# A change to a kernel

A Trainium2 kernel in Tile. Each change is traced through the code before it is run; then its result is given, and at the end why.

## The inputs

From the reference program:

~~~python
D_MODEL = 1024
BATCH = 1
SEQ = 1024
DEPTH = 2
HEAD_DIM = 64
N_HEADS = D_MODEL // HEAD_DIM
INNER = N_HEADS * HEAD_DIM
ROT_DIM = HEAD_DIM // 4
ROPE_THETA = 500000.0
DSWA_GROUPS = ((128, 1), (512, 4), (2048, 16))
N_GROUPS = len(DSWA_GROUPS)
BLOCK = 128
N_MIXERS = 2
EPS = 1e-6
FOX_IN = 4 * INNER + N_HEADS
DSW_IN = 3 * N_GROUPS * INNER + INNER
kernel_name = "fox_dilated_swa_gated_hybrid"
_drawn_inputs = setup_inputs
def setup_inputs(seed: int = 0) -> dict:
    key = jax.random.key(seed)
    ks = jax.random.split(key, 13)
    n_fox = (DEPTH + 1) // N_MIXERS
    n_dsw = DEPTH // N_MIXERS
    f32 = jnp.float32
    x = jax.random.normal(ks[0], (BATCH, SEQ, D_MODEL), f32)
    offset = jax.random.randint(ks[1], (BATCH, 1), 0, 4096, dtype=jnp.int32)
    positions = offset + jnp.arange(SEQ, dtype=jnp.int32)[None, :]
    norm_g = 1.0 + 0.02 * jax.random.normal(ks[2], (DEPTH, D_MODEL), f32)
    fox_w_in = jax.random.normal(ks[3], (n_fox, D_MODEL, FOX_IN), f32) * D_MODEL ** -0.5
    fox_b_f = jax.random.uniform(ks[4], (n_fox, N_HEADS), f32, minval=1.0, maxval=4.0)
    fox_q_norm = 1.0 + 0.02 * jax.random.normal(ks[5], (n_fox, HEAD_DIM), f32)
    fox_k_norm = 1.0 + 0.02 * jax.random.normal(ks[6], (n_fox, HEAD_DIM), f32)
    fox_w_out = jax.random.normal(ks[7], (n_fox, INNER, D_MODEL), f32) * (2 * INNER) ** -0.5
    dsw_w_in = jax.random.normal(ks[8], (n_dsw, D_MODEL, DSW_IN), f32) * D_MODEL ** -0.5
    dsw_q_norm = 1.0 + 0.02 * jax.random.normal(ks[9], (n_dsw, N_GROUPS, HEAD_DIM), f32)
    dsw_k_norm = 1.0 + 0.02 * jax.random.normal(ks[10], (n_dsw, N_GROUPS, HEAD_DIM), f32)
    dsw_w_out = jax.random.normal(ks[11], (n_dsw, INNER, D_MODEL), f32) * (2 * INNER) ** -0.5
    return {"x": x, "positions": positions, "norm_g": norm_g,
            "fox_w_in": fox_w_in, "fox_b_f": fox_b_f, "fox_q_norm": fox_q_norm,
            "fox_k_norm": fox_k_norm, "fox_w_out": fox_w_out,
            "dsw_w_in": dsw_w_in, "dsw_q_norm": dsw_q_norm, "dsw_k_norm": dsw_k_norm,
            "dsw_w_out": dsw_w_out}
def setup_inputs(seed=0):
    import zlib
    import numpy as np
    out = dict(_drawn_inputs(seed))
    spreads = {}
    factors = {'norm_g': 8.0, 'fox_q_norm': 8.0, 'fox_k_norm': 8.0, 'dsw_q_norm': 8.0, 'dsw_k_norm': 8.0}
    for name, (base, spread) in spreads.items():
        noise = np.random.default_rng([zlib.crc32(name.encode()), seed]).standard_normal(out[name].shape)
        drawn = base * np.exp(spread * noise) if base else spread * noise
        out[name] = __import__('jax').numpy.asarray(drawn.astype(out[name].dtype))
    for name, factor in factors.items():
        out[name] = (out[name] * factor).astype(out[name].dtype)
    return out
~~~

## The kernel

This version passes the check below. Parts that the changes do not touch are left out, as marked.

~~~python
import heapq
from contextlib import ExitStack
import numpy as np
import concourse.bass as bass
import concourse.tile as tile
from concourse import mybir
from concourse.masks import make_identity
from concourse._compat import with_exitstack
F32 = mybir.dt.float32
F32R = mybir.dt.float32r
F16 = mybir.dt.float16
BF16 = mybir.dt.bfloat16
I32 = mybir.dt.int32
AF = mybir.ActivationFunctionType
ALU = mybir.AluOpType
AX = mybir.AxisListType
PSUM = bass.MemoryType.PSUM
DRAM = bass.MemoryType.DRAM
P = 128
D = 1024
S = 1024
KT = D // P
NT = S // P
NH = 16
HD = 64
NHP = NH // 2
ROT = HD // 4
NG = 3
EPS = 1e-6
THETA = 500000.0
# ... lines 31 to 36 stand in the diff
    if g == 0:
        return slice(t * P, (t + 1) * P, 1)
    if g == 1:
        z, b = t // 2, t % 2
        return slice(z + 512 * b, z + 512 * b + 4 * 127 + 1, 4)
    return slice(t, t + 8 * 127 + 1, 8)
def tile_cols(g, t):
    if g < 2:
        return slice(t * P, (t + 1) * P, 1)
    a = 2 * P * (t % 4) + t // 4
    return slice(a, a + 2 * 127 + 1, 2)
class Flow:
    def __init__(self):
        self.now = self.seq = 0
        self.heap = []
    def at(self, slot, fn):
        heapq.heappush(self.heap, (slot, self.seq, fn))
        self.seq += 1
# ... lines 55 to 62 left out
def trunk(ctx, tc, ins, out, cfg):
# ... lines 64 to 67 left out
    norm_g, gains, b_f = ins["norm_g"], ins["gains"], ins["b_f"]
    w_fox, w_dsw = ins["w_fox"], ins["w_dsw"]
    w_fgate, w_fo, w_gate, w_do = ([ins[f"{n}{i}"] for i in range(3)] for n in ("w_fgate", "w_fo", "w_gate", "w_do"))
    def pool(name, bufs, space=None):
# ... lines 72 to 74 left out
    const = pool("const", 1)
    w_p = pool("w", 1)
    sb = pool("sb", 2)
    sm = pool("sm", 4)
    ps_pj = pool("ps_pj", 3, PSUM)
    ps_s = pool("ps_s", 3, PSUM)
    ps_o = pool("ps_o", 2, PSUM)
    dram = pool("dram", 1, DRAM)
    flow = Flow()
    layer = {}
    def next_layer(bufs):
# ... lines 86 to 88 left out
        layer["cm"] = tc.tile_pool(name="layer", bufs=1)
        layer["pool"] = layer["cm"].__enter__()
    def lay(shape, dtype, name, tag):
        return layer["pool"].tile(shape, dtype, name=name, tag=tag, bufs=layer["bufs"][tag])
    next_layer(cfg["l1"])
    y_d = dram.tile([S, D], F32, name="y_d")
    x1_d = dram.tile([D, S], F32, name="x1_d")
    xn_d = dram.tile([D, S], F32, name="xn_d")
    xm_d = dram.tile([D, S], F32, name="xm_d")
    c_d = dram.tile([NH, S], F32, name="c_d")
    gs_d = dram.tile([S, D], F32, name="gs_d")
    og_d = dram.tile([2, NHP, S, 132], F32, name="og_d")
    ident = const.tile([P, P], F32, name="ident")
    make_identity(nc, ident)
    band = const.tile([P, 2 * P], F32, name="band")
    nc.gpsimd.memset(band, 0.0)
    nc.gpsimd.affine_select(band, band, [[-1, 2 * P]], ALU.is_ge, NEG, base=P, channel_multiplier=1)
    nc.gpsimd.affine_select(band, band, [[1, 2 * P]], ALU.is_ge, NEG, base=0, channel_multiplier=-1)
    tri = band[:, P:]
    ident_b = const.tile([P, P], BF16, name="ident_b")
# ... lines 109 to 115 stand in the diff
    ek = const.tile([P, 4], F32, name="ek")
    iek = const.tile([P, 4], F32, name="iek")
    def pow2_floor(dst, src):
        nc.vector.tensor_single_scalar(dst.bitcast(I32), src.bitcast(I32), 0x7F800000, ALU.bitwise_and)
    def gain_tables():
        gb = lay([P, 4, 2, HD], F32, name="gb", tag="ga")
        nc.sync.dma_start(gb, gains.partition_broadcast(P))
        nc.vector.scalar_tensor_tensor(gr[:, :, 1], gb[:, :, 0], HD ** -0.5, gb[:, :, 1], ALU.mult, ALU.mult)
        nc.vector.memset(gr[:, :, 0], 1.0)
        nc.vector.tensor_reduce(ek, gb[:, :, 1, :ROT], AX.X, ALU.max, apply_absolute_value=True)
        pow2_floor(ek, ek)
        nc.vector.tensor_scalar(ek, ek, 2.0 ** -60, 2.0 ** 60, ALU.max, ALU.min)
        nc.vector.reciprocal(iek, ek)
# ... lines 129 to 140 left out
    def rotary_tables():
# ... lines 142 to 147 left out
        ang, hi, rnd, acc, tmp = (rt[:, i] for i in range(5))
        lo = ang
# ... lines 150 to 152 left out
        inv = 1.0 / (2.0 * np.pi)
# ... lines 154 to 164 left out
        nc.vector.scalar_tensor_tensor(acc, hi, c3, acc, ALU.mult, ALU.add)
        for src, cc in ((lo, c1), (hi, c2), (hi, c1)):
            nc.vector.tensor_scalar(tmp, src, cc, None, ALU.mult)
# ... lines 168 to 170 left out
        tp = float(np.nextafter(np.float32(2.0 * np.pi), np.float32(0)))
        nc.scalar.activation(sn[:, :, half:], acc, AF.Sin, scale=tp)
        nc.scalar.activation(sn[:, :, :half], acc, AF.Sin, scale=-tp)
        nc.vector.tensor_scalar(acc, acc, 0.25, None, ALU.add)
        wrap(acc)
        nc.scalar.activation(cs[:, :, :half], acc, AF.Sin, scale=tp)
        nc.vector.tensor_copy(cs[:, :, half:], cs[:, :, :half])
        exp_tables()
# ... lines 179 to 184 stand in the diff
    peak = const.tile([P, 2, 3 * NT], F32, name="peak")
    ones_f = sb.tile([P, P], F32, name="ones_f", tag="n2k", bufs=cfg["nb"])
# ... lines 187 to 198 stand in the diff
            ws = ps_s.tile([P, 512], F32, name="ws", tag="s")[:, :n]
# ... lines 200 to 263 stand in the diff
        for k in range(KT):
            for i, (a, j) in enumerate(((xh, 0), (xh, 1), (xl, 0))):
                nc.tensor.matmul(ps[:, :n], a[:, k, cols], w.slab(k, j), start=(k == 0 and i == 0), stop=(k == KT - 1 and i == 2))
            if k % 2:
                flow.tick()
        return ps
    def project_t(h, w, done):
        under["ps"] = None
        n = w.n // P
        todo = []
        for b in range(2):
            ms = [[m] for m in range(n)] if h else [list(range(n))]
            for mm in ms:
                for ks in [range(KT)] if h else [range(4), range(4, KT - 1), range(KT - 1, KT)]:
                    todo.extend((b, m, k) for m in mm for k in ks)
        s0 = flow.now
        ps = {}
        for i, (b, m, k) in enumerate(todo):
            if h == 0:
                assert all((t, (k > 3) + (k > 6)) in turned for t in range(4 * b, 4 * b + 4)), (b, k, turned)
            if k == 0:
                ps[m] = ps_pj.tile([P, 512], F32, name="pj", tag="pj")
            for x, (j, a) in enumerate(((0, yh), (0, yl), (1, yh))):
                nc.tensor.matmul(ps[m], w.slab(k, j)[:, m * P : (m + 1) * P], a[:, k, 512 * b : 512 * (b + 1)], start=(k == 0 and x == 0), stop=(k == KT - 1 and x == 2))
            if k == KT - 1:
                done(b, PARTS[h][0] // P + m, ps[m])
            while (flow.now - s0) * len(todo) < 4 * NT * (i + 1):
                flow.tick()
    def transpose_rows(row, k0, n, t, layer):
        pt = ps_s.tile([P, 512], F32, name="pt", tag="s")
        for j in range(n):
            nc.tensor.transpose(pt[:, j * P : (j + 1) * P], row[:, j * P : (j + 1) * P], ident)
        pv = pt[:, : n * P].rearrange("p (k s) -> p k s", k=n)
        dh = yh[:, k0 : k0 + n, t * P : (t + 1) * P]
        c = sy[:, layer : layer + 1]
        with tc.high_priority(cfg["ph_"]):
            nc.scalar.activation(dh, pv, AF.Copy, scale=c)
            nc.vector.scalar_tensor_tensor(yl[:, k0 : k0 + n, t * P : (t + 1) * P], pv, c, dh, ALU.mult, ALU.subtract)
    def inv_sqrt(y, v, n, a):
        nc.scalar.activation(y, v, AF.Ln)
        nc.scalar.activation(y, y, AF.Exp, scale=-0.5)
# ... lines 305 to 324 stand in the diff
    def y_scale_end(layer):
        c = sy[:, layer : layer + 1]
        nc.vector.tensor_mul(c, c, low[:, layer : layer + 1])
    def heads_begin():
# ... lines 329 to 335 stand in the diff
            ps[:, : 4 * HD].rearrange("p (a b d) -> p a b d", a=2, b=2),
            gr[:, gi].unsqueeze(2).broadcast_to([P, 2, 2, HD]),
        )
        nc.scalar.activation(sq[:, t % 2], ps[:, : 4 * HD], AF.Square)
        if t % 2:
# ... lines 341 to 348 stand in the diff
        nc.vector.tensor_reduce(w["ss"], sq.rearrange("p i (b d) -> p i b d", d=HD), AX.X, ALU.add)
        v = w["v"] = sm.tile([P, 2, 4], F32, name="rs_v", tag="rs_v4")
        nc.vector.tensor_scalar(v, w["ss"], 1.0 / HD, eps, ALU.mult, ALU.add)
    def heads_pair(gi, t, hd):
        u, sq, w = hd
        if gi > 0:
            half = ROT // 2
            ti = (gi - 1) * NT + t
            c = cs[:, ti : ti + 2].unsqueeze(2)
            s = sn[:, ti : ti + 2].unsqueeze(2)
            ra = sm.tile([P, 2, 4, ROT], F32, name="ra", tag="ra", bufs=2)
            rb = sm.tile([P, 2, 4, ROT], F32, name="rb", tag="rb", bufs=2)
            nc.gpsimd.tensor_mul(ra, u[:, :, :, :ROT], c.broadcast_to([P, 2, 4, ROT]))
# ... lines 362 to 367 left out
        nc.scalar.activation(r, r, AF.Exp, scale=-0.5)
# ... lines 369 to 376 left out
        def turn():
            qk_t = lay([P, 12, P], F16, name="qk_t", tag="qk_t")
# ... lines 379 to 389 left out
    def scores(s, qk, i, e, keys, more):
        c0 = 0
        for kk, j, cnt in keys:
            for h, blk in enumerate((2 + e, 4 + e)):
                nc.tensor.matmul(
                    s[:, c0 : c0 + cnt * P].rearrange("p (c s) -> p c s", c=cnt),
                    qk[:, i, blk],
                    kk[:, j : j + cnt, e],
                    start=(h == 0),
                    stop=(h == 1 and not more),
# ... lines 400 to 412 stand in the diff
                pg = project(w, tile_cols(0, t))
                if w.n > n:
                    after(t, pg[:, n : w.n], w.inv)
                ps = pg[:, :n]
                e = sb.tile([P, n], F32, name="ge", tag="n2k", bufs=cfg["nb"])
                nc.vector.tensor_scalar(e, ps, w.inv, -44.0, ALU.mult, ALU.max)
                nc.scalar.activation(e, e, AF.Exp, scale=-1.0)
                nc.scalar.activation(e, e, AF.Ln, bias=1.0)
                nc.scalar.activation(e, e, AF.Exp, scale=-1.0)
# ... lines 422 to 429 stand in the diff
        for p, acc in exps:
            nc.scalar.activation(p, p, AF.Exp, bias=acc, scale=-1.0)
        for e, cols, p, pool_l in splits:
            if cfg["ph"]:
                nc.scalar.copy(ph[:, e, 0, cols], p)
            else:
                nc.vector.tensor_copy(ph[:, e, 0, cols], p)
            (nc.gpsimd if pool_l else nc.vector).tensor_sub(ph[:, e, 1, cols], p, ph[:, e, 0, cols])
        nc.sync.dma_start_transpose(pt, ph.rearrange("p e a k -> p (e a k)"))
        return pt.rearrange("p (e a k) s -> p e a k s", a=2, e=ne)
    def pv(o, e, blocks, vt):
        n = len(blocks)
        for b, (hi, lo, j) in enumerate(blocks):
            nc.tensor.matmul(o[:, e, :], hi, vt[:, j, e, HD:], start=(b == 0), stop=False, skip_group_check=True)
            nc.tensor.matmul(o[:, e, :HD], hi, vt[:, j, e, :HD], start=False, stop=False, skip_group_check=True)
            nc.tensor.matmul(o[:, e, :], lo, vt[:, j, e, HD:], start=False, stop=(b == n - 1), skip_group_check=True)
    exp_tables()
    gt = const.tile([P, KT], F32, name="gt")
    gt2 = const.tile([P, KT], F32, name="gt2")
# ... lines 449 to 456 stand in the diff
            nc.sync.dma_start(xts[t, h].rearrange("p (k s) -> p k s", k=4), ins["xt"][t, :, 4 * h : 4 * h + 4, :])
    def load_row(t):
        xrs[t] = lay([P, D], F32, name="xrow", tag="ptt")
        nc.sync.dma_start(xrs[t], x[t * P : (t + 1) * P, :])
    def row_factor(t):
        xr = xrs.pop(t)
        v = sm.tile([P, 4], F32, name="nv", tag="nv")
        nc.scalar.activation(xr, xr, AF.Square, accum_out=v[:, 1:2])
        nc.vector.tensor_scalar(v[:, 0:1], v[:, 1:2], 1.0 / D, EPS, ALU.mult, ALU.add)
# ... lines 466 to 523 stand in the diff
    bfb = const.tile([P, NH], F32, name="bfb")
    nc.sync.dma_start(bfb, b_f.partition_broadcast(P))
    zt = lay([P, NT, NH], F32, name="zt", tag="p")
    def forget_logits(t, ps, inv):
        nc.vector.scalar_tensor_tensor(zt[:, t], ps, inv, bfb, ALU.mult, ALU.add)
        if t < NT - 1:
            return
        a = lay([P, NT, NH], F32, name="fa", tag="p")
        nc.vector.scalar_tensor_tensor(a, zt, -1.0, zt, ALU.mult, ALU.max)
        nc.scalar.activation(a, a, AF.Exp, scale=-1.0)
        nc.scalar.activation(a, a, AF.Ln, bias=1.0)
        nc.vector.tensor_scalar(zt, zt, -1.0, 0.0, ALU.mult, ALU.max)
# ... lines 536 to 556 left out
    def load_bc(hp, h, es=(0, 1)):
# ... lines 558 to 560 left out
    def fox_tile(hp, t, kts, vt, sl):
# ... lines 562 to 568 left out
        ps = {0: [], 1: []}
        def score(e, c):
            a, b = pieces[c]
            if e == 0 and c == 0:
                gs = st["gs"] = lay([P, P], F32, name="gsf", tag="gsl")
# ... lines 574 to 592 left out
            pl = (cfg["pl"] & 1, cfg["pl"] >> 1 & 1)
            if c < len(pieces) - 1 or both and e == 0:
                return
            if both:
# ... lines 597 to 601 left out
                pt = p_transpose(2, nk, exps, splits)
                for i in range(2):
                    ptl[i] = [(pt[:, i, 0, j], pt[:, i, 1, j], j) for j in range(t + 1)]
            else:
                exps = [(p, accs[e]) for p in ps[e]]
                splits = [(0, slice(*pieces[i]), ps[e][i], pl[i]) for i in range(2)]
                pt = p_transpose(1, nk, exps, splits)
# ... lines 609 to 621 left out
                nc.vector.scalar_tensor_tensor(y[:, e * HD : (e + 1) * HD], o[:, e, :HD], rec[:, e : e + 1], st["gs"][:, e * HD : (e + 1) * HD], ALU.mult, ALU.mult)
# ... lines 623 to 627 left out
        for e in range(2):
            for c in range(len(pieces)):
                urgent(lambda e=e, c=c: score(e, c), "ps", sl + ts[e * len(pieces) + c])
            urgent(lambda e=e: values(e), "pv", sl + LP + tv[e])
    def turn_y(t, g, slots):
        for h, (n, (s0, s1)) in enumerate(zip((4, 3), slots)):
            def load(h=h, n=n, s1=s1):
                yt = lay([P, 512], F32, name="yt", tag="ga")
                nc.sync.dma_start(yt[:, : n * P], y_d[tile_rows(g, t), 512 * h : 512 * h + n * P])
                def go():
                    transpose_rows(yt, 4 * h, n, t, g)
                    turned.add((t, h))
                flow.at(s1, go)
            flow.at(s0, load)
    def turn_last(y, t, s, layer):
        def go():
# ... lines 644 to 654 stand in the diff
            flow.at(s0 + 8, lambda: y_scale(0))
        if hp == NHP - 1:
            y_scale_end(0)
        for h, e, slot in cfg["bc"]:
# ... lines 659 to 670 stand in the diff
                    flow.at(flow.now + (6 if hp < NHP - 1 else 4), lambda turn=turn, kts=kts: kts.append(turn()))
                for i in range(2):
                    tt = t - 1 + i
                    fox_tile(hp, tt, kts, vt, s0 + (cfg["due"][tt] if hp < NHP - 1 else 4 * tt + 18))
# ... lines 675 to 681 stand in the diff
    def grown(b, m, ps):
        xr = sb.tile([P, 512], F32, name="xr", tag="n2k", bufs=cfg["nb"])
        nc.sync.dma_start(xr, ins["xp"][m, b])
        xv = xr.rearrange("p (z s) -> p z s", z=4)
        nc.vector.scalar_tensor_tensor(xv, ps.rearrange("p (s z) -> p z s", z=4), w.inv, xv, ALU.mult, ALU.add)
        nc.sync.dma_start(halves(x1_d, m, b), xv)
        xg = lay([P, 512], F32, name="xg", tag="p")
        nc.scalar.activation(xg, xr, AF.Copy, scale=gt2[:, m : m + 1])
        nc.sync.dma_start(halves(xn_d, m, b), xg.rearrange("p (z s) -> p z s", z=4))
        if m == 0:
            nc.scalar.activation(acc[:, b], xr, AF.Square)
        else:
            sq = lay([P, 512], F32, name="nsq", tag="p")
# ... lines 695 to 701 left out
    def factors(b):
# ... lines 703 to 705 left out
        y = fac2[b] = lay([P, 512], F32, name="fy", tag="qk_t")
        nc.vector.tensor_scalar(v, so, 1.0 / D, EPS, ALU.mult, ALU.add)
        inv_sqrt(y, v, 1, a)
    def take(b, m):
        xs = lay([P, 2, 512], F32, name="xs", tag="ptt")
        for i in range(2):
            nc.sync.dma_start(xs[:, i].rearrange("p (z s) -> p z s", z=4), halves(xn_d, m + i, b))
        def split(i):
            nc.vector.tensor_mul(xs[:, i], xs[:, i], fac2[b])
            xv = xs[:, i].rearrange("p (z s) -> p z s", z=4)
            dh, dl = (a[:, m + i, 512 * b : 512 * (b + 1)].rearrange("p (s z) -> p z s", z=4) for a in (xh, xl))
            nc.scalar.copy(dh, xv)
            (nc.gpsimd if i else nc.vector).tensor_sub(dl, xv, dh)
# ... lines 719 to 725 stand in the diff
        if h == 2:
            for b, (loads, t0) in enumerate((((14, 15, 18, 21), 23), ((30, 31, 34, 37), 39))):
                for m in range(0, KT, 2):
                    def get(b=b, m=m, s1=s0 + t0 + m):
                        split = take(b, m)
                        for i in range(2):
# ... lines 732 to 743 stand in the diff
            odd_keys()
    masks = {}
    def odd_keys():
        par_i = lay([P, P], I32, name="par_i", tag="gsl")
        nc.gpsimd.iota(par_i, [[1, P]], base=P, channel_multiplier=-1)
        nc.vector.tensor_single_scalar(par_i, par_i, 1, ALU.bitwise_and)
        par = lay([P, P], F32, name="par", tag="par")
# ... lines 751 to 757 stand in the diff
        look, at = [], [0]
        for i in range(2):
            b = ((t0 + i), i, 0)[g]
            look.append([t0 + i - 1, t0 + i] if b > 0 else [t0 + i])
            at.append(at[i] + 2 * len(look[i]) * P)
        n = at[2]
        st = {}
        def score():
            st["p"] = lay([P, n], F32, name="p", tag="p")
            st["dst"] = get()
            ss = [ps_s.tile([P, 512], F32, name="s2", tag="s") for e in range(2)]
# ... lines 769 to 773 left out
            for i in range(2):
                acc = st["dst"][:, i, :, 65]
                nb = len(look[i])
# ... lines 777 to 782 left out
            ph = lay([P, 2, n], F16, name="ph", tag="ph")
            pt = st["pt"] = lay([P, 2, n // P, P], F16, name="ptt", tag="ptt")
# ... lines 785 to 787 left out
        def values():
            pt, dst = st["pt"], st["dst"]
            ob = ps_o.tile([P, 512], F32, name="ob", tag="o")
            o = ob[:, : N2 * (HD + 1)].rearrange("p (i e d) -> p i e d", i=2, e=2)
            for i in range(2):
                nb = len(look[i])
# ... lines 794 to 832 left out
    def load_cmb(hp, t, cmb):
        assert all((hp, g, i) in written for g, i in [(0, i) for i in range(NT)] + [(2, t // 2), (2, t // 2 + 4)])
        cmb[1] = lay([P, CB, P], F32, name="gsd", tag="gsl")
        for gg in range(2):
            nc.sync.dma_start(
                cmb[0][:, 1 + gg].rearrange("p t e d -> p t (e d)"),
                pair_rows(og_d[gg, hp], t),
            )
        nc.sync.dma_start(cmb[1], pair_rows(gs_d[:, hp * P : (hp + 1) * P], t))
    def reload_x(t):
        for h in range(2):
            xt = lay([P, 4, P], F32, name="x2", tag="ga")
            nc.sync.dma_start(xt, xm_d.rearrange("(h k p) c -> h p k c", k=4, p=P)[h, :, :, t * P : (t + 1) * P])
            def split(h=h, xt=xt):
                dh = xh[:, 4 * h : 4 * h + 4, t * P : (t + 1) * P]
                nc.scalar.copy(dh, xt)
# ... lines 849 to 860 stand in the diff
                reload_x(t)
            ps = project(w, tile_cols(g, t))
# ... lines 863 to 869 stand in the diff
            with tc.high_priority(cfg["ph_"]):
                qks = [qks[-1], heads_pair(g + 1, t0, hd)()]
            if g != 1:
                def done(og, ob, g=g, hp=hp, t0=t0):
                    nc.scalar.copy(og[:, :, :, : HD + 1], ob[:, : N2 * (HD + 1)].rearrange("p (i e d) -> p i e d", i=2, e=2))
                    rows = og_d[g // 2, hp].rearrange("(i p) d -> i p d" if g == 0 else "(p i) d -> i p d", p=P)
                    nc.sync.dma_start(rows[t0 : t0 + 2].rearrange("i p d -> p i d"), og.rearrange("p i e d -> p i (e d)"))
                    written.update(((hp, g, t0), (hp, g, t0 + 1)))
                dsw_pair(g, t0, qks, vt, done, lambda: lay([P, 2, 2, 66], F32, name="og", tag="og"), LSD, LPD)
            else:
                cmb = {}
                def get(cmb=cmb):
                    cmb[0] = lay([P, 3, CB, 2, 66], F32, name="cmb", tag="cmb")
                    return cmb[0][:, 0]
                def done(dst, ob, hp=hp, t=t, cmb=cmb):
                    if hp == NHP - 1:
                        combine(hp, t, cmb, ob)
                    else:
                        flow.at(flow.now + 1, lambda: combine(hp, t, cmb, ob))
                dsw_pair(g, t0, qks, vt, done, get, LSD, LPD)
                flow.at(flow.now + LSD + 2, lambda hp=hp, t0=t0, cmb=cmb: load_cmb(hp, t0, cmb))
                flow.at(flow.now + LSD + LPD - 5, lambda cmb=cmb: weigh(cmb))
# ... lines 892 to 898 stand in the diff
        nc.sync.dma_start(xr, x1_d[m * P : (m + 1) * P, c])
# ... lines 900 to 911 stand in the diff
    wi = a["fox_w_in"][0]
    wd = a["dsw_w_in"][0]
    def parts(w):
        w = w.reshape(KT, P, D).transpose(1, 0, 2)
        return [c(w[:, :, c0 : c0 + n]) for c0, n in PARTS]
    r = {}
    r["x"] = c(a["x"][0])
    ps = a["positions"][0]
    cols = [ps[tile_rows(g, t)] for g in range(3) for t in range(NT)]
    r["xt"] = c(r["x"].reshape(NT, P, KT, P).transpose(0, 3, 2, 1))
    r["xp"] = c(r["x"].reshape(2, P, 4, KT, P).transpose(3, 0, 4, 2, 1).reshape(KT, 2, P, 512))
    for i, nm in enumerate(("norm_gt", "norm_gt2")):
        r[nm] = c(a["norm_g"][i].reshape(KT, P).T)
# ... lines 925 to 938 left out
def kernel(**inputs):
# ... lines 940 to 944 left out
    for name, arr in arrays.items():
        feed[f"in_{name}"] = arr
        ins[name] = nc.dram_tensor(f"in_{name}", arr.shape, mybir.dt.from_np(arr.dtype), kind="ExternalInput").ap()
# ... lines 948 to 952 left out
~~~

## The check

Each version is built for the chip and then run in the instruction-level simulator with its race detector on. The run must end, and the outputs must be finite and agree with the reference within bounds. A version can fail by a data race, a semaphore race, a deadlock, NaN or inf, wrong values, a read of memory that it has not written, or a refusal by the build. The simulator fills memory that was never written with NaN and refuses most reads of bytes that still belong to an earlier tile. Tile gives a tile its slot at its first write; tiles of one tag take their slots in the order in which the code first writes them, while other ready work may be reordered; a deadlock over slots is found when the kernel is built.

## Change 1, to the kernel above

~~~diff
--- before.py
+++ after.py
@@ -31,6 +31,7 @@
 NEG = -1.0e30
 BIG = 3.0e38
 CB = 2
+VS = 2.0 ** -15
 PARTS = ((0, 384), (384, 256), (640, 384))
 N2 = 2 * CB
 def tile_rows(g, t):
@@ -109,7 +110,8 @@
     nc.vector.tensor_copy(ident_b, ident)
     tri_b = const.tile([P, P], BF16, name="tri_b")
     nc.vector.tensor_copy(tri_b, tri)
-    xh, xl, yh, yl = (const.tile([P, KT, S], F16, name=n) for n in ("xh", "xl", "yh", "yl"))
+    xh, xl = (const.tile([P, KT, S], F16, name=n) for n in ("xh", "xl"))
+    yh, yl = xh, xl
     gr = const.tile([P, 4, 2, HD], F32, name="gr")
     sg = const.tile([P, 4], F32, name="sg")
     isg = const.tile([P, 4], F32, name="isg")
@@ -179,6 +181,7 @@
     def exp_tables():
         tc.keep_in_program_order(nc.scalar.preload_act_table_set("natural_log_exp_and_others"))
     sx = const.tile([P, 2], F32, name="sx")
+    isx = const.tile([P, 2], F32, name="isx")
     sy = const.tile([P, 2], F32, name="sy")
     low = const.tile([P, 2], F32, name="low")
     nc.vector.memset(low, 2.0 ** 60)
@@ -187,12 +190,13 @@
     nc.vector.memset(ones_f, 1.0)
     ones = const.tile([P, P], F32R, name="ones")
     nc.vector.tensor_copy(ones, ones_f)
-    def root_floor(e, q, lo, hi):
-        nc.vector.tensor_scalar(e, q, 1, 0x7FC00000, ALU.logical_shift_right, ALU.bitwise_and)
+    def root_floor(q):
+        e = q.bitcast(I32)
+        nc.vector.tensor_scalar(e, e, 1, 0x7FC00000, ALU.logical_shift_right, ALU.bitwise_and)
         nc.vector.tensor_scalar(e, e, float(127 << 22), None, ALU.add)
         nc.vector.tensor_single_scalar(e, e, 0x7F800000, ALU.bitwise_and)
-        nc.vector.tensor_scalar(e, e, float((127 + lo) << 23), float((127 + hi) << 23), ALU.max, ALU.min)
-    def spread_sums(src, n):
+        return e
+    def spread_sums(src, n, lo, hi):
         if under.get("ps") is not None:
             ws = under["ps"][:, 384 : 384 + n]
         else:
@@ -200,64 +204,77 @@
         nc.tensor.matmul(ws, ones.bitcast(src.dtype), src, start=True, stop=True)
         v1 = sm.tile([P, 1], F32, name="v1", tag="v1")
         nc.vector.tensor_reduce(v1, ws, AX.X, ALU.add)
+        nc.vector.tensor_scalar(v1, v1, lo, hi, ALU.max, ALU.min)
         return v1
     under = {}
     turned = set()
     class Weights:
-        def __init__(self, src, n, layer, kind):
-            self.src, self.n, self.layer, self.kind = src, n, layer, kind
+        def __init__(self, src, layer, kind):
+            self.src, self.n, self.layer, self.kind = src, src.shape[2], layer, kind
             self.raw, self.pairs = {}, {}
-            self.vm = sm.tile([P, KT // 2], F32, name="vm", tag="vm")
-            self.vm2 = sm.tile([P, KT // 2], F32R, name="vm2", tag="vm2")
         def load(self, i):
-            self.raw[i] = w_p.tile([P, 2, 384], F32, name="raw", tag="raw", bufs=4)
+            self.raw[i] = w_p.tile([P, 2, 384], F32, name="raw", tag="raw", bufs=cfg["rbufs"])
             nc.sync.dma_start(self.raw[i][:, :, : self.n], self.src[:, 2 * i : 2 * i + 2, :])
         def bound(self, i):
-            nc.vector.tensor_reduce(self.vm[:, i : i + 1], self.raw[i][:, :, : self.n], AX.XY, ALU.max, apply_absolute_value=True)
+            if not hasattr(self, "vm"):
+                self.vm = sm.tile([P, KT // 2], F32, name="vm", tag="vm")
+                self.vm2 = sm.tile([P, KT // 2], F32R, name="vm2", tag="vm2")
+            raw = self.raw[i][:, :, : self.n]
+            if i % 2:
+                jk = sb.tile([P, 2, self.n], F16, name="jk", tag="jk", bufs=1)
+                nc.scalar.activation(jk, raw, AF.Square, accum_out=self.vm[:, i : i + 1])
+            else:
+                nc.vector.tensor_reduce(self.vm[:, i : i + 1], raw, AX.XY, ALU.max, apply_absolute_value=True)
             if i == KT // 2 - 1:
-                nc.vector.tensor_mul(self.vm2, self.vm, self.vm)
+                v = [a.rearrange("p (a b) -> p a b", b=2) for a in (self.vm, self.vm2)]
+                nc.scalar.activation(v[1][:, :, 0], v[0][:, :, 0], AF.Square)
+                nc.scalar.copy(v[1][:, :, 1], v[0][:, :, 1])
         def scale(self):
-            v1 = spread_sums(self.vm2, KT // 2)
-            e = v1.bitcast(I32)
-            root_floor(e, e, -16, 40)
-            f = self.f = sm.tile([P, 6], F32, name="ws_f", tag="ws_f")
-            sw, t2, inv = (f[:, i : i + 1] for i in range(3))
-            self.sw, self.inv = sw, inv
-            nc.vector.tensor_scalar(sw.bitcast(I32), e, -1.0, float(268 << 23), ALU.mult, ALU.add)
-            by = sy if self.kind == "out" else sx
-            nc.vector.tensor_mul(t2, sw, by[:, self.layer : self.layer + 1])
-            nc.vector.reciprocal(inv, t2)
+            e = root_floor(spread_sums(self.vm2, KT // 2, 2.0 ** -40, 2.0 ** 60))
+            f = self.f = sm.tile([P, 5], F32, name="ws_f", tag="ws_f")
+            self.sw, t2, self.inv = (f[:, i : i + 1] for i in range(3))
+            by, ly = sy if self.kind == "out" else sx, slice(self.layer, self.layer + 1)
+            nc.vector.tensor_scalar(self.sw.bitcast(I32), e, -1.0, float(268 << 23), ALU.mult, ALU.add)
+            if self.kind == "qkv":
+                nc.vector.tensor_scalar(t2, self.sw, by[:, ly], 2.0, ALU.mult, ALU.max)
+                nc.vector.tensor_scalar(self.sw, t2, 2.0 ** 30, isx[:, ly], ALU.min, ALU.mult)
+                nc.vector.tensor_scalar(t2, t2, 2.0 ** 30, None, ALU.min)
+                self.t2, self.eps = t2, f[:, 3:4]
+                nc.scalar.activation(self.eps, t2, AF.Square, scale=EPS ** 0.5)
+                nc.vector.tensor_tensor(low[:, ly], low[:, ly], self.sw, ALU.min)
+            else:
+                nc.vector.tensor_mul(t2, self.sw, by[:, ly])
             if self.kind != "qkv":
-                return
-            self.eps, self.col, self.vs = (f[:, i : i + 1] for i in range(3, 6))
-            nc.vector.scalar_tensor_tensor(self.eps, t2, EPS, t2, ALU.mult, ALU.mult)
-            nc.vector.tensor_scalar(self.col, t2, 2.0 ** -15, 2.0 ** -14, ALU.mult, ALU.max)
-            nc.vector.tensor_scalar(self.col, self.col, 2.0 ** 15, None, ALU.min)
-            nc.vector.tensor_mul(self.vs, self.col, inv)
-            lw = low[:, self.layer : self.layer + 1]
-            nc.vector.tensor_tensor(lw, lw, sw, ALU.min)
+                nc.vector.reciprocal(self.inv, t2)
         def split(self, i, own=False):
             raw, n = self.raw[i][:, :, : self.n], self.n
             w = self.pairs[i] = w_p.tile([P, 2, 2, 384], F16, name="w", tag="w", bufs=cfg["wbufs"])
-            if own or (cfg["wl"][self.layer] >> i) & 1:
+            if own or i != cfg["wpool"]:
                 nc.scalar.activation(w[:, 0, :, :n], raw, AF.Copy, scale=self.sw)
                 nc.vector.scalar_tensor_tensor(w[:, 1, :, :n], raw, self.sw, w[:, 0, :, :n], ALU.mult, ALU.subtract)
             else:
-                nc.gpsimd.tensor_scalar(raw, raw, self.sw, None, ALU.mult)
+                nc.gpsimd.tensor_scalar(raw, raw, self.sw, 1.0, ALU.mult, ALU.mult)
                 nc.scalar.copy(w[:, 0, :, :n], raw)
                 nc.gpsimd.tensor_sub(w[:, 1, :, :n], raw, w[:, 0, :, :n])
         def slab(self, k, j):
             return self.pairs[k // 2][:, j, k % 2, : self.n]
-        def ahead(self):
-            s0 = flow.now
-            for i in range(KT // 2):
-                flow.at(s0 + cfg["wload"][i], lambda i=i: self.load(i))
-                flow.at(s0 + cfg["wbound"][i], lambda i=i: self.bound(i))
-                flow.at(s0 + cfg["wsplit"][i], lambda i=i: self.split(i))
-            flow.at(s0 + cfg["wscale"], self.scale)
-            return self
-    def part(src, i, layer, kind):
-        return Weights(src[i], src[i].shape[2], layer, kind)
+    order = [(hp, 0) for hp in range(NHP)] + [(hp, g) for hp in range(NHP) for g in (2, 1)]
+    blocks = [Weights(a, 0, "gate") for a in w_fgate] + [Weights(w_fox[hp], 0, "qkv") for hp in range(NHP)]
+    blocks += [Weights(a, 0, "out") for a in w_fo] + [Weights(a, 1, "gate") for a in w_gate]
+    blocks += [Weights(w_dsw[g, hp], 1, "qkv") for hp, g in order] + [Weights(a, 1, "out") for a in w_do]
+    upto = [0]
+    def next_block():
+        i, s0 = upto[0], flow.now
+        upto[0] += 1
+        for j in range(KT // 2):
+            if i + 2 < len(blocks):
+                flow.at(s0 + cfg["wload"][j], lambda j=j: blocks[i + 2].load(j))
+            if i + 1 < len(blocks):
+                flow.at(s0 + cfg["wbound"][j], lambda j=j: blocks[i + 1].bound(j))
+                flow.at(s0 + cfg["wsplit"][j], lambda j=j: blocks[i + 1].split(j))
+        if i + 1 < len(blocks):
+            flow.at(s0 + cfg["wscale"], blocks[i + 1].scale)
+        return blocks[i]
     def project(w, cols):
         n = w.n
         ps = under["ps"] = ps_pj.tile([P, 512], F32, name="pj", tag="pj")
@@ -305,20 +322,25 @@
         nc.vector.tensor_mul(a, y, y)
         nc.vector.scalar_tensor_tensor(a, a, -0.5, v, ALU.mult, ALU.mult)
         nc.vector.scalar_tensor_tensor(y, a, 1.5, y, ALU.add, ALU.mult)
-    def load_gbc(layer):
-        gbc = lay([P, D], F32, name="gbc", tag="ph")
-        nc.sync.dma_start(gbc, norm_g[layer].partition_broadcast(P))
-        gm = sm.tile([P, 1], F32, name="gm", tag="gm")
-        nc.vector.tensor_reduce(gm, gbc, AX.X, ALU.max, apply_absolute_value=True)
-        pow2_floor(gm, gm)
-        nc.vector.tensor_scalar(gm, gm, 2.0 ** -40, 2.0 ** 40, ALU.max, ALU.min)
-        nc.vector.tensor_scalar(sx[:, layer : layer + 1].bitcast(I32), gm.bitcast(I32), -1.0, float(263 << 23), ALU.mult, ALU.add)
+    def gain_scale(layer, g):
+        gm = sm.tile([P, 2], F32, name="gm", tag="gm")
+        nc.vector.tensor_reduce(gm[:, 0:1], g, AX.X, ALU.max, apply_absolute_value=True)
+        pt = ps_s.tile([P, 512], F32, name="pg", tag="s")
+        nc.tensor.transpose(pt[:1, :P], gm[:, 0:1], ident)
+        nc.vector.tensor_reduce(gm[:1, 1:2], pt[:1, :P], AX.X, ALU.max)
+        nc.tensor.matmul(pt[:, P : P + 1], ones[:1].bitcast(F32), gm[:1, 1:2], start=True, stop=True)
+        gs = sm.tile([P, 1], F32, name="gs", tag="gs")
+        nc.vector.tensor_scalar(gs, pt[:, P : P + 1], 2.0 ** -12, 2.0 ** 20, ALU.max, ALU.min)
+        pow2_floor(gs, gs)
+        ly = slice(layer, layer + 1)
+        nc.vector.tensor_scalar(sx[:, ly].bitcast(I32), gs.bitcast(I32), -1.0, float(263 << 23), ALU.mult, ALU.add)
+        nc.vector.tensor_scalar(isx[:, ly], gs, 2.0 ** -9, None, ALU.mult)
+        nc.vector.tensor_scalar(g, g, sx[:, ly], None, ALU.mult)
     def y_scale(layer):
         g = sm.tile([P, 2], F32, name="yg", tag="yg")
         nc.vector.tensor_reduce(g[:, 0:1], peak[:, layer], AX.X, ALU.max)
         nc.vector.tensor_mul(g[:, 1:2], g[:, 0:1], g[:, 0:1])
-        e = spread_sums(g[:, 1:2], 1).bitcast(I32)
-        root_floor(e, e, -30, 60)
+        e = root_floor(spread_sums(g[:, 1:2], 1, 2.0 ** -60, 2.0 ** 100))
         c = sy[:, layer : layer + 1]
         nc.vector.tensor_scalar(c.bitcast(I32), e, -1.0, float((2 * 127 - 17) << 23), ALU.mult, ALU.add)
         nc.vector.tensor_mul(c, c, sx[:, layer : layer + 1])
@@ -329,7 +351,7 @@
         u = sb.tile([P, 2, 4, HD], F32, name="u", tag="u", bufs=cfg["ub"])
         sq = sb.tile([P, 2, 4 * HD], F32, name="sq", tag="sq", bufs=cfg["qb"])
         return u, sq, {}
-    def heads_tile(ps, gi, t, hd, vt, vs, eps):
+    def heads_tile(ps, gi, t, hd, vt, eps):
         u, sq = hd[:2]
         nc.vector.tensor_mul(
             u[:, t % 2].rearrange("p (a b) d -> p a b d", a=2),
@@ -341,8 +363,8 @@
             with tc.high_priority(cfg["ph_"]):
                 heads_sums(ps, eps, hd)
         pv = ps[:, 256:384].rearrange("p (e d) -> p e d", e=2)
-        nc.scalar.activation(vt[:, t, :, HD : 2 * HD], pv, AF.Copy, scale=vs)
-        nc.vector.scalar_tensor_tensor(vt[:, t, :, :HD], pv, vs, vt[:, t, :, HD : 2 * HD], ALU.mult, ALU.subtract)
+        nc.scalar.activation(vt[:, t, :, HD : 2 * HD], pv, AF.Copy, scale=VS)
+        nc.vector.scalar_tensor_tensor(vt[:, t, :, :HD], pv, VS, vt[:, t, :, HD : 2 * HD], ALU.mult, ALU.subtract)
     def heads_sums(ps, eps, hd):
         sq, w = hd[1:]
         w["ss"], w["a"], w["y"] = (ps[:, 384 + 8 * i : 392 + 8 * i].rearrange("p (i b) -> p i b", i=2) for i in range(3))
@@ -400,13 +422,13 @@
                     skip_group_check=True,
                 )
             c0 += cnt * P
-    def v_tile(vs):
+    def v_tile(t2):
         vt = lay([P, NT, 2, 129], F16, name="vt", tag="vt")
-        nc.scalar.activation(vt[:, :, :, 128], vs.unsqueeze(2).broadcast_to([P, NT, 2]), AF.Copy)
+        nc.scalar.activation(vt[:, :, :, 128], t2.unsqueeze(2).broadcast_to([P, NT, 2]), AF.Copy, scale=VS)
         return vt
-    def gates(src, w, nxt, layer, before=None, after=None):
+    def gates(layer, before=None, after=None):
         for h, (c0, n) in enumerate(PARTS):
-            w2 = part(src, h + 1, layer, "gate").ahead() if h < 2 else nxt().ahead()
+            w = next_block()
             for t in range(NT):
                 if h == 0 and before is not None:
                     before(t)
@@ -422,8 +444,6 @@
                 nc.vector.scalar_tensor_tensor(e, e, w.inv, ps, ALU.mult, ALU.mult)
                 nc.vector.tensor_reduce(peak[:, layer, h * NT + t : h * NT + t + 1], e, AX.X, ALU.max, apply_absolute_value=True)
                 nc.sync.dma_start(gs_d[t * P : (t + 1) * P, c0 : c0 + n], e)
-            w = w2
-        return w
     def p_transpose(ne, nk, exps, splits):
         ph = lay([P, ne, 2, nk], F16, name="ph", tag="ph")
         pt = lay([P, ne * 2 * nk // P, P], F16, name="ptt", tag="ptt")
@@ -449,8 +469,7 @@
     xts, xrs, fac = {}, {}, {}
     def second_gains():
         nc.sync.dma_start(gt2, ins["norm_gt2"])
-        load_gbc(1)
-        nc.vector.tensor_scalar(gt2, gt2, sx[:, 1:2], None, ALU.mult)
+        gain_scale(1, gt2)
     def load_xt(t):
         for h in range(2):
             xts[t, h] = lay([P, 512], F32, name=f"xt{h}", tag="ga")
@@ -466,58 +485,72 @@
         inv_sqrt(v[:, 3:4], v[:, 0:1], 1, v[:, 2:3])
         dg = fac[t] = sm.tile([P, P], F32, name="dg", tag="dg", bufs=2)
         nc.vector.tensor_scalar(dg, ident, v[:, 3:4], None, ALU.mult)
-    def gain_xt(t, h, own=False):
-        xv = xts[t, h].rearrange("p (k s) -> p k s", k=4)
-        (nc.vector if own else nc.gpsimd).tensor_mul(xv, xv, gt[:, 4 * h : 4 * h + 4].unsqueeze(2).broadcast_to([P, 4, P]))
-    def split_xt(t):
+    def spread_factor(t):
         nb = ps_s.tile([P, 512], F32, name="nb", tag="s")
         nc.tensor.matmul(nb[:, :P], ones.bitcast(F32), fac.pop(t), start=True, stop=True)
+        return nb[:, :P]
+    def column_factor(t):
+        sq = lay([P, D], F32, name="xsq", tag="ptt")
+        nb = ps_s.tile([P, 512], F32, name="nb", tag="s")
+        for h in range(2):
+            nc.scalar.activation(sq[:, 512 * h : 512 * (h + 1)], xts[t, h], AF.Square)
+            for k in range(4 * h, 4 * h + 4):
+                nc.tensor.matmul(nb[:, :P], ones.bitcast(F32), sq[:, k * P : (k + 1) * P], start=(k == 0), stop=(k == KT - 1))
+        v, a, y = (nb[:, i * P : (i + 1) * P] for i in (1, 2, 3))
+        r = sm.tile([P, P], F32, name="dg", tag="dg", bufs=2)
+        nc.vector.tensor_scalar(v, nb[:, :P], 1.0 / D, EPS, ALU.mult, ALU.add)
+        nc.scalar.activation(r, v, AF.Ln)
+        nc.scalar.activation(r, r, AF.Exp, scale=-0.5)
+        nc.scalar.activation(a, r, AF.Square)
+        c = sm.tile([P, P], F32, name="cf", tag="dg", bufs=2)
+        nc.vector.tensor_copy(c, v)
+        nc.vector.scalar_tensor_tensor(a, a, -0.5, c, ALU.mult, ALU.mult)
+        nc.vector.scalar_tensor_tensor(y, a, 1.5, r, ALU.add, ALU.mult)
+        return y
+    def gain_xt(t, own=False):
+        for h in range(2):
+            xv = xts[t, h].rearrange("p (k s) -> p k s", k=4)
+            (nc.vector if own else nc.gpsimd).tensor_mul(xv, xv, gt[:, 4 * h : 4 * h + 4].unsqueeze(2).broadcast_to([P, 4, P]))
+    def split_xt(t, nb):
         for h in range(2):
             xv = xts.pop((t, h)).rearrange("p (k s) -> p k s", k=4)
-            nc.vector.tensor_mul(xv, xv, nb[:, :P].unsqueeze(1).broadcast_to([P, 4, P]))
+            nc.vector.tensor_mul(xv, xv, nb.unsqueeze(1).broadcast_to([P, 4, P]))
             dh = xh[:, 4 * h : 4 * h + 4, t * P : (t + 1) * P]
             nc.scalar.copy(dh, xv)
             (nc.gpsimd if t > 1 and h else nc.vector).tensor_sub(xl[:, 4 * h : 4 * h + 4, t * P : (t + 1) * P], xv, dh)
-    w = part(w_fgate, 0, 0, "gate")
-    load_row(0)
+    w = blocks[0]
+    load_xt(0)
     nc.sync.dma_start(gt, ins["norm_gt"])
-    load_xt(0)
-    w.load(0)
-    w.load(1)
-    load_gbc(0)
-    w.load(2)
-    w.load(3)
-    load_row(1)
+    for i in range(KT // 2):
+        w.load(i)
     load_xt(1)
     load_row(2)
     load_xt(2)
-    row_factor(0)
-    nc.vector.tensor_scalar(gt, gt, sx[:, 0:1], None, ALU.mult)
-    for h in range(2):
-        gain_xt(0, h)
+    gain_scale(0, gt)
+    nb = column_factor(0)
+    gain_xt(0)
+    split_xt(0, nb)
     for i in range(KT // 2):
         w.bound(i)
     w.scale()
-    split_xt(0)
     for i in range(KT // 2):
         w.split(i, True)
-    row_factor(1)
-    for h in range(2):
-        gain_xt(1, h)
-    split_xt(1)
+    for i in range(KT // 2):
+        blocks[1].load(i)
+    nb = column_factor(1)
+    gain_xt(1)
+    split_xt(1, nb)
     row_factor(2)
-    for h in range(2):
-        gain_xt(2, h)
+    gain_xt(2)
     def x_ready(t):
         if t + 3 < NT:
             load_row(t + 3)
             load_xt(t + 3)
         if t + 2 < NT:
-            split_xt(t + 2)
+            split_xt(t + 2, spread_factor(t + 2))
         if t + 3 < NT:
             row_factor(t + 3)
-            for h in range(2):
-                gain_xt(t + 3, h)
+            gain_xt(t + 3)
         if t == 0:
             flow.at(36, second_gains)
             flow.at(40, gain_tables)
@@ -644,11 +677,9 @@
             transpose_rows(y, KT - 1, 1, t, layer)
             turned.add((t, 2))
         flow.at(s, go)
-    def fox_weights(hp):
-        return Weights(w_fox[hp], 384, 0, "qkv")
-    w = gates(w_fgate, w, lambda: fox_weights(0), 0, x_ready, forget_logits)
+    gates(0, x_ready, forget_logits)
     for hp in range(NHP):
-        w2 = (fox_weights(hp + 1) if hp + 1 < NHP else part(w_fo, 0, 0, "out")).ahead()
+        w = next_block()
         s0 = flow.now
         if hp == 0:
             load_bc(0, 0)
@@ -659,12 +690,12 @@
             if hp + 1 - h < NHP:
                 flow.at(s0 + slot, lambda n=hp + 1 - h, h=h, e=e: load_bc(n, h, (e,)))
         kts = []
-        vt = v_tile(w.col)
+        vt = v_tile(w.t2)
         for t in range(NT):
             ps = project(w, tile_cols(0, t))
             if t % 2 == 0:
                 hd = heads_begin()
-            heads_tile(ps, 0, t, hd, vt, w.vs, w.eps)
+            heads_tile(ps, 0, t, hd, vt, w.eps)
             if t % 2:
                 with tc.high_priority(cfg["ph_"]):
                     turn = heads_pair(0, t - 1, hd)
@@ -675,7 +706,6 @@
             if hp == NHP - 1:
                 a = max(flow.now + 1, s0 + cfg["due"][t] - 4 * NT + cfg["lpf"] + 9)
                 turn_y(t, 0, [(flow.now + 1, flow.now + 8), (a, a + 7)])
-        w = w2
     acc = lay([P, 2, 512], F32, name="sacc", tag="vt")
     def halves(d, m, b):
         return d.rearrange("(m p) (z b s) -> m b p z s", p=P, z=4, b=2)[m, b]
@@ -719,7 +749,7 @@
             nc.sync.dma_start(halves(xm_d, m + i, b), xv)
         return split
     for h in range(len(PARTS)):
-        w2 = (part(w_fo, h + 1, 0, "out") if h < 2 else part(w_gate, 0, 1, "gate")).ahead()
+        w = next_block()
         s0 = flow.now
         if h == 1:
             rotary_tables()
@@ -732,12 +762,7 @@
                             flow.at(s1 + i, lambda i=i: split(i))
                     flow.at(s0 + loads[m // 2], get)
         project_t(h, w, grown)
-        w = w2
     turned.clear()
-    order = [(hp, 0) for hp in range(NHP)] + [(hp, g) for hp in range(NHP) for g in (2, 1)]
-    def dsw_weights(ci):
-        hp, g = order[ci]
-        return Weights(w_dsw[g, hp], 384, 1, "qkv")
     def switch(t):
         if t == NT - 1:
             next_layer(cfg["l2"])
@@ -751,7 +776,7 @@
         nc.vector.tensor_scalar(par, par_i, NEG, None, ALU.mult)
         nc.gpsimd.affine_select(par, par, [[-1, P]], ALU.is_ge, NEG, base=0, channel_multiplier=1)
         masks[2] = par
-    w = gates(w_gate, w, lambda: dsw_weights(0), 1, switch)
+    gates(1, switch)
     written = set()
     def dsw_pair(g, t0, qks, vt, done, get, LSD, LPD):
         mask = masks.get(g)
@@ -849,12 +874,12 @@
                 nc.vector.tensor_sub(xl[:, 4 * h : 4 * h + 4, t * P : (t + 1) * P], xt, dh)
             flow.at(flow.now + 5 + h, split)
     for ci, (hp, g) in enumerate(order):
-        w2 = (dsw_weights(ci + 1) if ci + 1 < len(order) else part(w_do, 0, 1, "out")).ahead()
+        w = next_block()
         if ci == 0:
             flow.at(flow.now + 8, lambda: y_scale(1))
         if ci == len(order) - 1:
             y_scale_end(1)
-        vt = v_tile(w.col)
+        vt = v_tile(w.t2)
         qks = [None]
         for t in range(NT):
             if ci == NHP - 1:
@@ -863,7 +888,7 @@
             LSD, LPD = cfg["lsd"][max(0, ci - len(order) + 3)]
             if t % 2 == 0:
                 hd = heads_begin()
-            heads_tile(ps, g + 1, t, hd, vt, w.vs, w.eps)
+            heads_tile(ps, g + 1, t, hd, vt, w.eps)
             if t % 2 == 0:
                 continue
             t0 = t - 1
@@ -892,7 +917,6 @@
                 if hp == NHP - 1:
                     for i in range(2):
                         turn_y(t0 + i, 1, [(flow.now + a + 2 * i, flow.now + b + 2 * i) for a, b in cfg["ty2"]])
-        w = w2
     def finished(b, m, ps):
         xr = sb.tile([P, 512], F32, name="xr", tag="n2k", bufs=cfg["nb"])
         c = slice(512 * b, 512 * (b + 1))
@@ -900,12 +924,11 @@
         nc.vector.scalar_tensor_tensor(xr, ps, w.inv, xr, ALU.mult, ALU.add)
         nc.sync.dma_start(out[m * P : (m + 1) * P, c], xr)
     for h in range(len(PARTS)):
-        w2 = part(w_do, h + 1, 1, "out").ahead() if h < 2 else None
+        w = next_block()
         project_t(h, w, finished)
-        w = w2
     flow.drain()
     layer["cm"].__exit__(None, None, None)
-CFG = dict(pin=1, bc=((1, 0, 26), (1, 1, 28), (0, 0, 38), (0, 1, 46)), wl=(0xA, 0xA), ps=0, pv=100, ph_=100, ph=1, wbufs=8, pl=3, um=3, lpf=8, lsd=((16, 16), (16, 14), (14, 11)), ty2=((0, 4), (1, 5)), hb=1, ub=2, qb=1, nb=3, fox=(((0, 0, 2, 2), (2, 4)), ((0, 0), (4, 4))), due=(29, 33, 39, 45, 35, 41, 49, 57), l1=dict(ga=7, ptt=3, ph=2, p=4, qk_t=6, vt=3, gsl=3), l2=dict(ga=4, cmb=3, ptt=3, ph=2, p=2, qk_t=3, og=3, vt=3, gsl=3, par=1), wload=(2, 4, 6, 9), wbound=(8, 10, 12, 15), wscale=20, wsplit=(21, 23, 25, 27))
+CFG = dict(pin=1, bc=((1, 0, 26), (1, 1, 28), (0, 0, 38), (0, 1, 46)), wpool=3, rbufs=8, ps=0, pv=100, ph_=100, ph=1, wbufs=8, pl=3, um=3, lpf=8, lsd=((16, 16), (16, 14), (14, 11)), ty2=((0, 4), (1, 5)), hb=1, ub=2, qb=1, nb=3, fox=(((0, 0, 2, 2), (2, 4)), ((0, 0), (4, 4))), due=(29, 33, 39, 45, 35, 41, 49, 57), l1=dict(ga=7, ptt=3, ph=2, p=4, qk_t=6, vt=3, gsl=3), l2=dict(ga=4, cmb=3, ptt=3, ph=2, p=2, qk_t=3, og=3, vt=3, gsl=3, par=1), wload=(18, 20, 22, 24), wbound=(0, 1, 3, 4), wscale=8, wsplit=(10, 16, 22, 12))
 def host_layout(inputs):
     a = {k: np.asarray(v) for k, v in inputs.items()}
     c = np.ascontiguousarray
~~~

### Trace

1. Hunks in order:
   - `VS` is added.
   - `yh, yl = xh, xl` aliases the two operand pairs. `isx` is added.
   - `root_floor` loses its clamp and `spread_sums` gains one.
   - `Weights`: `vm`/`vm2` are made lazily, odd slabs use `Square` with `accum_out` (tag `jk`), `f` is `[P, 5]`, `raw` gets 8 slots, and `next_block` replaces `ahead`.
   - `gain_scale` replaces `load_gbc`. `heads_tile` and `v_tile` use `VS` and `t2`.
   - `gates` and the loops call `next_block`. `column_factor` (tags `ptt`, `s`, `dg`) serves x tiles 0 and 1. `CFG` slots move.

2. Aliasing, layer 0. Does a `y` write reach `xh` columns that are still to be projected?
   - `turn_y(t, 0, ...)` is called only for `hp == NHP - 1`, after `project(w, tile_cols(0, t))`. That is the last reader of columns `t*P:(t+1)*P`.
   - For t=0 the first transpose slot is `flow.now + 8`. Projections of tiles 1 and 2 then read columns 128..383, which are disjoint.
   - `turn_last` writes row KT-1 of the same columns after `fox_tile`, later still.
   - All gate stages are earlier. Tile orders each write after the reads traced before it.

3. Aliasing, out-projection to layer 1. `take`/`split` writes `xh` while `project_t` reads `yh`, now the same bytes.
   - At h=2, `todo` has 2*3*8 = 48 items over 32 slots. The item with i=23, last of b=0, comes at slot 16.
   - Splits of b=0 run at `t0 + m + i` = 23..30 and write columns 0..511. By then only b=1 (columns 512..1023) is read.
   - Splits of b=1 run at 39..46, after slot 32, when no `yh` reader is left. Gate tile 4 begins near slot 48.
   - No `y` value is overwritten before its use, because h=2 is the last out part.

4. Aliasing, layer 1. The last block is (7, 1), with `tile_cols(1, t)` = `t*P:(t+1)*P`.
   - `turn_y(t0 + i, 1, ...)` follows the projections of t0 and t0+1, and it writes exactly those columns.
   - `reload_x` belongs to ci = 7, long before. Nothing writes x after block (7, 1).

5. Block bookkeeping. `blocks` holds 3+8+3+3+24+3 = 44, and `next_block` is called 3 (gates), 8, 3, 3, 24, 3 times, in the same order.
   - Block 0 is prepared by hand and block 1 is loaded by hand. Call i loads i+2 and bounds, scales and splits i+1.
   - Bounds are at 0, 1, 3, 4, scale at 8, splits at 10, 16, 22, 12, loads at 18..24, and a stage has 32 ticks. Each load therefore precedes its bound by a stage.
   - The body of `tick` is left out. A slot equal to `flow.now` is taken as due on the next tick.

6. Slots of `raw` and `w`. In stage i, `raw` holds block i+1 (4) and takes block i+2 (4). Block i's raws were last read by its splits in stage i-1, so 8 suffice.
   - `w` holds block i (4) and takes block i+1 (4). Block i-1's last reader was the previous stage's projection.
   - The first-write order 0, 3, 1, 2 makes no cycle, since all four older tiles are finished.
   - `ws_f` has 4 slots for two live blocks.

7. `spread_sums` in the projection's bank. `ws = under["ps"][:, 384 : 384 + n]` uses `start=True`, and the Trainium skill's PSUM page says this clears the bits of the whole bank. Can slot 8 fall inside an open group?
   - `project` ticks after k = 1, 3, 5, 7, so slot 8 comes at k=7 of t=1, after `stop`. Old slot 20 has the same remainder modulo 4.
   - Tile 1 is odd, so `heads_sums` also uses columns 384 up. The reduce to `v1` is traced before `heads_tile` writes there, and the two are ordered by overlap.
   - `y_scale` at s0+8 uses the same columns, with its own ordered matmul and reduce.
   - The clear leaves data, and the finished group is only read. Closed.

8. The bound. Even slabs give max, then `Square`. Odd slabs give a sum of squares, then `copy`.
   - `v[1][:, :, 0]` and `[:, :, 1]` together write all four columns of `vm2`, as F32R, before the matmul.
   - A full sum is a valid and looser bound. For random weights with sigma 1/32 the root is near 14, floor 8, so `sw` = 2^(268-130-127) = 2^11.
   - Scaled weights are near 64. The fp16 high part plus the low remainder keeps ample bits.
   - `jk` squares are small, so fp16 does not overflow, and the accumulator column is F32.

9. Scales. With gains near 8, `gs` = 8, `sx` = 2^(9-3) = 2^6 and `isx` = 8*2^-9 = 2^-6, exact inverses.
   - `t2` = 2^17, and `sw = min(t2, 2^30) * isx` returns 2^11. The column `t2*VS` is 4.
   - Limits 2 and 2^30 give 2^-14 to 2^15 in fp16, all normal and finite. V times `VS` carries the same factor, so it cancels in the division.
   - `eps` = EPS*t2^2, as before. The visible qkv loops do not read `w.inv`; gates and out blocks still compute it.
   - `low` takes the new `sw` for each qkv block before `y_scale_end`: block 7 is scaled in stage hp=6.
   - sy is about 2^(-17-8+6+11) = 2^-8. y then lies roughly between 2^-9 and a few units, and the low part holds the remainder down to 2^-24. No wrong value is indicated.

10. `gain_scale`. `gm[:, 0:1]` is transposed to `pt[:1, :P]`, reduced into `gm[:1, 1:2]`, and spread by a K=1 matmul to `pt[:, P : P + 1]`.
    - Every byte read is written first. The matmul's clear comes after the reduce through `gm`. VectorE reads one PSUM operand each time.
    - `gt` is loaded by DMA before the call, and `gt2` inside `second_gains`.

11. `column_factor`. Eight F32 matmuls accumulate into `nb[:, :P]`, with start at k=0 and stop at k=7.
    - `v`, `a`, `y` lie in columns 128..511 of that bank and are written by VectorE or ScalarE as F32, which the PSUM page allows.
    - The two-tensor operations pair PSUM `a` with SBUF `c` or `r`, keeping to the one-PSUM-input rule.
    - `(-0.5*r^2*v + 1.5)*r` is the right refinement. The squares read x before `gain_xt` changes it in place.
    - `dg` with 2 slots holds `r` and `c`. The next call or `row_factor(2)` waits only for earlier users. `ptt` has row 2 and two `xsq` in 3 slots.
    - `ga` holds 6 of 7 after three loads. Tile 3's two need one from tile 0, which is already split.

12. Space. Aliasing frees 2*8*1024*2 = 32 KiB a partition. Four more `raw` slots cost 12 KiB and `jk` costs 1.5 KiB.

13. Weighing. The riskiest access is the write of `yh` over `xh`, closed by `turn_y` following the last projection of the same columns and by split slots 23 and 39 against 16 and 32. Remaining doubt lies in unseen lines and operand legality of the tiny transpose. The forecast is a pass.

Verdict before the run: it passes the check (chance of passing: 82 in 100).

### Result

The version passed the check. It also gave the right result on a Trainium2 chip.

## Why change 1 passed

A near version read memory that it had not written, or went out of bounds:

~~~text
RuntimeError: Attempt to read data for sbuf tensor ws_f_23668 (id: 2918) accessed memory that's potentially conflicting with
  - ws_f_10274 (line 234, id: 1348)
~~~

From that version to this one:

~~~diff
--- before.py
+++ after.py
@@ -925,5 +925,6 @@
         nc.sync.dma_start(out[m * P : (m + 1) * P, c], xr)
     for h in range(len(PARTS)):
-        project_t(h, next_block(), finished)
+        w = next_block()
+        project_t(h, w, finished)
     flow.drain()
     layer["cm"].__exit__(None, None, None)
~~~

The place most easily broken is the free name `w` in `finished`, which is looked up when `finished` runs. `finished` scales by `w.inv`. In this version `inv` is written only under `if self.kind != "qkv":`, by `nc.vector.reciprocal(self.inv, t2)`. For a "qkv" block `self.inv` is only a name for column 2 of `f`; the printed lines write columns 0, 1 and 3.

Before the last loop, `w` is bound by `w = next_block()` in the `order` loop to the final "qkv" block. The line that keeps the result right is `w = next_block()` ahead of `project_t(h, w, finished)`: it rebinds `w` to an "out" block, whose `inv` is computed. `grown` is protected by the same pair of lines in its loop.

The near version passed `next_block()` straight in. The product used the right slabs, but `finished` read the old `w`. The message names a read of `ws_f_23668` whose bytes may still belong to `ws_f_10274`: likely column 2 of the "qkv" block's tile, in a reused slot. The message does not name the column or the instruction. The rule comes from the code and the message. The alias `yh, yl = xh, xl` holds because columns are overwritten after their last projection.

The trace in hindsight. The forecast was right. Steps 2 to 4 carried it, closing the aliasing of x and y: slots 23..30 and 39..46 against 16 and 32 recount correctly. The deciding risk was only brushed: step 9 notes "gates and out blocks still compute it" of `inv`, but never asks which block the name `w` in `finished` and `grown` means when they run. Steps 5 and 7 lean on the left-out body of `tick`, and step 9's range for y is a guess; the passing check and chip run settle both as harmless for this input.

To carry over. When a field is no longer written for one kind of object, check every nested function that reads it through an outer name, and which object that name is bound to at the call.
